# A change to a kernel

A Trainium2 kernel in Tile. Each change is traced through the code before it is run; then its result is given, and at the end why.

## The inputs

From the reference program:

~~~python
D_MODEL = 1024
BATCH = 1
SEQ = 512
DEPTH = 2
GRID_W = 64
CTX_LEN = 256
N_EVEN = (DEPTH + 1) // 2
N_ODD = DEPTH // 2
EPS = 1e-6
ML_HEADS = 4
ML_DK = 64
ML_DV = 128
ML_CHUNK = 64
SC_WIDTH = D_MODEL // 2
CONV_K = 3
HYB_SIZES = (ML_HEADS * ML_DK, ML_HEADS * ML_DK, ML_HEADS * ML_DV, ML_HEADS * ML_DV, 4 * ML_HEADS, SC_WIDTH, SC_WIDTH, SC_WIDTH)
HYB_IN = sum(HYB_SIZES)
HYB_OUT = ML_HEADS * ML_DV + SC_WIDTH
ATT_HEADS = 16
KV_HEADS = 4
HEAD_DIM = 64
ATT_IN = (ATT_HEADS + 2 * KV_HEADS) * HEAD_DIM
Q_BLOCK = 128
ROPE_THETA = 10000.0
MLP_HIDDEN = 4 * D_MODEL
MEM_LEN = 256
ROPE_THETA_2 = 500000.0
MLA_HEADS = 8
MLA_NOPE = 64
MLA_ROPE = 32
MLA_V = 64
MLA_Q_LORA = 384
MLA_KV_LORA = 256
DIFF_HEADS = 8
DIFF_D = 64
DIFF_ROT = DIFF_D // 4
MEM_HEADS = 4
MEM_HD = 128
N_BRANCH = 3
D_FF = 4 * D_MODEL
DEEPNORM_ALPHA = (2 * DEPTH) ** 0.25
DEEPNORM_BETA = (8 * DEPTH) ** -0.25
LN_EPS = 1e-5
MLA_OUT = MLA_HEADS * MLA_V
DIFF_QK = DIFF_HEADS * 2 * DIFF_D
def setup_inputs(seed=0):
    out = dict(first_inputs(seed))
    for name, value in second_inputs(seed + 1).items():
        if name != "x":
            out[name + "_2"] = value
    return out
def setup_inputs(seed=0):
    import zlib
    import numpy as np
    out = dict(_drawn_inputs(seed))
    spreads = {}
    factors = {'mlstm_norm_g': 5.931,
     'q_norm_g': 8.0,
     'k_norm_g': 8.0,
     'b_gate_2': 8.0,
     'mla_q_norm_2': 8.0,
     'mla_kv_norm_2': 8.0,
     'mla_w_uq_2': 3.527,
     'diff_lambda_2': 5.394,
     'diff_subln_2': 8.0}
    for name, (base, spread) in spreads.items():
        noise = np.random.default_rng([zlib.crc32(name.encode()), seed]).standard_normal(out[name].shape)
        drawn = base * np.exp(spread * noise) if base else spread * noise
        out[name] = __import__('jax').numpy.asarray(drawn.astype(out[name].dtype))
    for name, factor in factors.items():
        out[name] = (out[name] * factor).astype(out[name].dtype)
    return out
~~~

## The kernel

This version passes the check below. Parts that the changes do not touch are left out, as marked.

~~~python
import math
from contextlib import ExitStack
import numpy as np
import concourse.bass as bass
import concourse.tile as tile
from concourse import mybir
F32 = mybir.dt.float32
F32R = mybir.dt.float32r
I32 = mybir.dt.int32
AF = mybir.ActivationFunctionType
ALU = mybir.AluOpType
AX = mybir.AxisListType
PSUM = bass.MemoryType.PSUM
DRAM = bass.MemoryType.DRAM
P = 128
# ... lines 16 to 173 left out
def _axial():
# ... lines 175 to 181 left out
    return np.stack([c, s], 1).astype(np.float32)
def host_arrays(i):
# ... lines 184 to 188 left out
    return {
# ... lines 190 to 196 left out
        "cc": np.ascontiguousarray(np.stack([i["c"][0], i["c_ctx"]])),
# ... lines 198 to 259 left out
class Kern:
# ... lines 261 to 274 left out
    def pool(self, es, name, bufs=1, space=None, side=None):
# ... lines 276 to 281 left out
    def t(self, pool, shape, dt=F32, tag=None, bufs=None):
        self.n += 1
        kw = {}
        if bufs is not None:
            kw["bufs"] = bufs
        return pool.tile(shape, dt, tag=tag or f"t{self.n}", name=f"{tag or 't'}_{self.n}", **kw)
# ... lines 288 to 348 left out
        to = self.pos + 1
# ... lines 350 to 466 left out
    def rms_stats(self, s, pp, wk):
# ... lines 468 to 476 left out
        st = self.t(pp, [P, 512], tag="st", bufs=2)
        self.colsum(st, acc, s.n)
        return self.rsqrt(self.meanvar(st[:, :s.n // P], s.n // P, 1024, 1e-6), s.n // P)
    def rms_apply(self, s, r, A, B, pp, wk):
        bc = self.t(pp, [P, 512], tag="st", bufs=2)
        self.bcast(bc, r, s.n // P)
        for b in range(KB):
            x = self.tmp(wk, s.n)
            self.nc.vector.scalar_tensor_tensor(out=x, in0=s.X[:, b, s.sl], scalar=A[:, b:b + 1], in1=bc[:, :s.n], op0=ALU.mult, op1=ALU.mult)
# ... lines 486 to 494 left out
    def ln_part(self, s, g, b_, pp, wk, out=None):
# ... lines 496 to 501 left out
        st = self.t(pp, [P, 512], tag="st", bufs=2)
        self.colsum(st, acc, n)
        mu = self.meanvar(st[:, :n // P], n // P, 1024, 0.0)
        bc = self.t(pp, [P, 512], tag="st", bufs=2)
        self.bcast(bc, mu, n // P)
        acc2 = self.tmp(wk, n, "acc", 2)
        for b in range(KB):
            x = X[:, b, s.sl]
            nc.vector.tensor_tensor(out=x, in0=x, in1=bc[:, :n], op=ALU.subtract)
# ... lines 511 to 514 left out
        st = self.t(pp, [P, 512], tag="st", bufs=2)
        self.colsum(st, acc2, n)
        r = self.rsqrt(self.meanvar(st[:, :n // P], n // P, 1024, 1e-5), n // P)
        bc = self.t(pp, [P, 512], tag="st", bufs=2)
        self.bcast(bc, r, n // P)
        for b in range(KB):
            x = X[:, b, s.sl]
            y = self.tmp(wk, n)
            nc.vector.scalar_tensor_tensor(out=y, in0=x, scalar=g[:, b:b + 1], in1=bc[:, :n], op0=ALU.mult, op1=ALU.mult)
# ... lines 524 to 530 left out
        self.run(self.gemm(outs, w, c0, P, [src(s) for s in streams], ks))
# ... lines 532 to 542 left out
    def mlp(self, n1, n2, L, full, parts, pp, wk, nk, evac, after, mid=None):
# ... lines 544 to 585 left out
    def build(self):
        nc, ctx = self.nc, self.ctx
        self.cp = self.pool(ctx, "const")
        self.sm = self.pool(ctx, "small")
# ... lines 590 to 620 left out
    def layer0(self, es, er):
# ... lines 622 to 625 left out
        with ExitStack() as e1:
# ... lines 627 to 647 left out
            nc.scalar.activation(out=th, in_=cc, func=AF.Tanh, scale=0.5)
# ... lines 649 to 690 left out
        pp = self.pool(es, "ps1", bufs=2, space=PSUM)
# ... lines 692 to 713 left out
    def mixer(self, es, Hx, Hc):
        nc = self.nc
        pm = self.pool(es, "mix")
        pp = self.pool(es, "psm", bufs=2, space=PSUM)
# ... lines 718 to 724 left out
        gp = self.t(rp, [P, 6, 4, 36], tag="gp")
# ... lines 726 to 728 left out
        nc.gpsimd.memset(gp, 0.0)
# ... lines 730 to 734 left out
        def block(w):
            o = [self.t(pp, [P, 512], tag="pc", bufs=1)[:, :TC], self.t(pp, [P, 512], tag="px")]
# ... lines 737 to 741 left out
        for nm, dst, sc in (("hq", q, 0.125), ("hk", k, 1.0)):
            for j in range(2):
                self.run(block(self.weight(f"{nm}{j}")))
                for d, s in parts(dst[:, j, :], self._o):
                    nc.scalar.activation(out=d, in_=s, func=AF.Copy, scale=sc)
# ... lines 747 to 750 left out
        for half in range(2):
            ws = [self.weight(f"hv{half}_0"), self.weight(f"hv{half}_1")]
            for i, (act, sl) in enumerate(tok):
                o = self.t(pp, [P, 512], tag="px")
                self.run(self.gemm_tok(o[:, :264], ws, act, sl, [0, 4]))
                nc.scalar.copy(out=va[:, i, 2 * half:2 * half + 2, 0:128], in_=o[:, 0:256].rearrange("p (h d) -> p h d", h=2))
                nc.vector.tensor_copy(out=gp[:, i, 2 * half, 0:4], in_=o[:, 256:260])
                nc.vector.tensor_copy(out=gp[:, i, 2 * half + 1, 32:36], in_=o[:, 260:264])
# ... lines 759 to 763 left out
        def G():
            for j in range(4):
                for c in block(self.weight(f"ho{j}")):
                    yield c
                for d, s in parts(og[:, j, :], self._o):
                    nc.scalar.activation(out=d, in_=s, func=AF.Tanh, scale=0.5)
# ... lines 770 to 799 left out
        with ExitStack() as e2:
            self.weave(self.mlstm(e2, e_rows, rp, pm, pp, q, kz, va, ktm, gp, og), G(), 1.0)
# ... lines 802 to 806 left out
    def mlstm(self, es, e_rows, rp, pm, pp, q, kz, va, ktm, gp, og):
# ... lines 808 to 812 left out
        def rows(dst, kind, bias):
            for lo, hi, tag in ((0, 2, "ms"), (2, 6, "ms")):
                ps = self.t(pp, [P, 512], tag=tag)
                for i, j in enumerate(range(lo, hi)):
                    o = ps[:R, i * P:(i + 1) * P]
                    self.mm(o, gp[:, j, kind, :], ident, start=True, stop=False)
                    self.mm(o, gp[:, NAT_B[j], kind + 1, :], rev, start=False, stop=True)
# ... lines 820 to 823 left out
        nc.scalar.activation(out=C_, in_=C_, func=AF.Exp, scale=-1.0)
# ... lines 825 to 847 left out
        nc.scalar.activation(out=E_, in_=E_, func=AF.Exp, scale=-1.0)
# ... lines 849 to 874 left out
        st = self.t(pm, [P, 2, 5, 2, 129], tag="st")
        for j in range(5):
            for d in range(2):
# ... lines 878 to 885 left out
                if j == 0:
                    nc.scalar.copy(out=st[:, d, 0].rearrange("p a b -> p (a b)"), in_=ps[:, :258])
                else:
                    for pr in range(2):
                        nc.vector.scalar_tensor_tensor(out=st[:, d, j, pr, :], in0=st[:, d, j - 1, pr, :], scalar=gbc[:, 2 * d + pr, j:j + 1], in1=ps[:, pr * 129:(pr + 1) * 129], op0=ALU.mult, op1=ALU.add)
# ... lines 891 to 907 left out
        for c in range(6):
# ... lines 909 to 914 left out
            for d in range(2):
# ... lines 916 to 939 left out
                for h in range(4):
# ... lines 941 to 943 left out
                    if j > 0:
                        self.mm(o, qe[64 * i:64 * i + 64, pr, :], st[64 * i:64 * i + 64, d, j - 1, pr, :], start=False, stop=True)
# ... lines 946 to 964 left out
    def softmax(self, S, out, scale, ssum):
# ... lines 966 to 969 left out
        if scale != 1.0:
            nc.vector.tensor_scalar(out=nm[:, 1:2], in0=b, scalar1=scale, scalar2=None, op0=ALU.mult)
            b = nm[:, 1:2]
        nc.scalar.activation(out=out, in_=S, func=AF.Exp, bias=b, scale=scale, accum_out=ssum)
# ... lines 974 to 992 left out
    def layer1_kv(self, ea):
# ... lines 994 to 1004 left out
        if True:
            with ExitStack() as e1:
# ... lines 1007 to 1015 left out
                def kproj(j, act, d):
                    o = self.t(pp, [P, 512], tag="px")[:, :d.stop - d.start]
# ... lines 1018 to 1020 left out
                def vproj(i):
                    act, sl = tok[i]
                    o = self.t(pp, [P, 512], tag="px")
# ... lines 1024 to 1026 left out
                tok = [(Hc, slice(0, P)), (Hc, slice(P, 2 * P))] + [(Hx, slice(i * P, (i + 1) * P)) for i in range(4)]
                for j in range(2):
                    kproj(j, Hc, slice(0, TC))
                vproj(0)
                vproj(1)
                for j in range(2):
                    kproj(j, Hx, slice(TC, TA))
                def kprep(j):
                    kf, sq = kfs[j]
                    st = self.t(pp, [P, 512], tag="st", bufs=2)
                    self.colsum(st, sq, TA, self.cs("ind2"))
                    r = self.rsqrt(self.meanvar(st[:, :12], 12, 64, 1e-6), 12)
                    bc = [self.t(pp, [P, 512], tag="st", bufs=2), self.t(pp, [P, 512], tag="bc", bufs=1)]
                    rx = self.t(xp, [P, 12, 64], tag="rx", bufs=1)
                    nc.scalar.copy(out=rx, in_=r.rearrange("p (h o) -> p h o", o=1).to_broadcast([P, 12, 64]))
                    yield
                    for i in range(6):
                        b = bc[i >= 2]
                        i0 = i if i < 2 else i - 2
                        self.mm(b[:, i0 * P:(i0 + 1) * P], rx[:, 2 * i:2 * i + 2, :].rearrange("p h o -> p (h o)"), self.cs("ident"))
                    kg = self.vec("kg")
                    nc.vector.scalar_tensor_tensor(out=kf[:, :TC], in0=kf[:, :TC], scalar=kg, in1=bc[0][:, :TC], op0=ALU.mult, op1=ALU.mult)
                    nc.vector.scalar_tensor_tensor(out=kf[:, TC:], in0=kf[:, TC:], scalar=kg, in1=bc[1], op0=ALU.mult, op1=ALU.mult)
                    self.rope(xp, kf[:, TC:], P, tab[:, 0, :], tab[:, 1, :], mask, kf[:, TC:])
                    for i in range(2):
                        s, hd = slice(64 * i, 64 * i + 64), 2 * j + i
                        o_ = slice(64 - 64 * i, 128 - 64 * i)
                        nc.scalar.copy(out=K2[s, hd, :], in_=kf[s, :])
                        nc.scalar.copy(out=K2[o_, hd, :], in_=kf[s, :])
                        for d, e in ((s, nc.vector), (o_, nc.gpsimd)):
                            e.tensor_tensor(out=K3[d, hd, :], in0=kf[s, :], in1=K2[s, hd, :].bitcast(F32), op=ALU.subtract)
                    yield
                gens = [kprep(0), kprep(1)]
                for i in range(2, 6):
                    vproj(i)
                    next(gens[(i - 2) // 2])
    def layer1_att(self, ea):
        nc = self.nc
        Hx, K2, K3, V, tab, g8 = self.H, self.K2, self.K3, self.V, self.tab, self.g8
        mask = [i ^ 16 for i in range(32)]
        if True:
            op = self.pool(ea, "o1")
            O = (self.t(op, [P, KB, T], F32R, tag="Oh"), self.t(op, [P, KB, T], F32R, tag="Ol"))
            with ExitStack() as e2:
                ap = self.pool(e2, "att1")
                pp = self.pool(e2, "psa", bufs=2, space=PSUM)
                self.mark("l1 att")
                self.att1(ap, pp, O)
        self.O1 = O
        xp = self.er1 = ExitStack()
        xp = self.pool(self.er1, "xmid", side="right")
        X = self.X = self.t(xp, [P, KB, T], tag="X")
        nc.sync.dma_start(out=X, in_=self.xd)
        with ExitStack() as e2:
            nk = self.pool(e2, "nrm1")
            pp = self.pool(e2, "ps2", bufs=6, space=PSUM)
            self.more(e2, 3, "aout")
            AB = self.rms_cols(self.cp, 1, 1)
            full = [Stream(X, Hx, 0, T, "x")]
            parts = [Stream(X, Hx, 0, 256, "x"), Stream(X, Hx, 256, 512, "x")]
            self.mark("aout")
            self.proj8("aout", [(k, k) for k in range(KB)], lambda s: tuple(o_[:, :, s.sl] for o_ in O), full, parts, pp, lambda s, n, o: self.res1(s, n, o, 16),
                       lambda s: self.rms_apply(s, self.rms_stats(s, pp, nk), *AB[0], pp, nk))
    def att1(self, ap, pp, O):
        nc = self.nc
        Hx, K2, K3, V, tab, g8 = self.H, self.K2, self.K3, self.V, self.tab, self.g8
        mask = [i ^ 16 for i in range(32)]
        ident = self.cs("ident")
        N = 64
        W, px, qf, sq, rx, t1, t2, Q = {}, {}, {}, {}, {}, {}, {}, {}
        small = []
        def proj(g, k):
            if k == 0:
                px[g] = self.t(pp, [P, 512], tag="px", bufs=1)
            w = W[g]
            ah, al = Hx
            for x, (a, c) in enumerate(((w[0], ah), (w[0], al), (w[1], ah))):
                self.mm(px[g], a[:, k, :P], c[:, k, :], start=k == 0 and x == 0, stop=k == KB - 1 and x == 2)
        def evac(g):
            qf[g] = self.t(ap, [P, T], tag="qf", bufs=2)
# ... lines 1107 to 1114 stand in the diff
            small.append(lambda: nc.vector.tensor_scalar(out=v, in0=st[:, :8], scalar1=1.0 / 64, scalar2=1e-6, op0=ALU.mult, op1=ALU.add))
            small.extend(ops)
            rx[g] = r
        def spread(g):
# ... lines 1119 to 1126 stand in the diff
            nc.vector.scalar_tensor_tensor(out=qf[g], in0=qf[g], scalar=g8, in1=bc, op0=ALU.mult, op1=ALU.mult)
        def rope1(g):
            t1[g] = self.t(ap, [P, T], tag="rp1", bufs=1)
            t2[g] = self.t(ap, [P, T], tag="rp2", bufs=1)
            nc.vector.stream_shuffle(out=t2[g], in_=qf[g], mask=mask)
            nc.gpsimd.tensor_tensor(out=t2[g], in0=t2[g], in1=tab[:, 1, :], op=ALU.mult)
        def rope2(g):
            nc.vector.tensor_tensor(out=t1[g], in0=qf[g], in1=tab[:, 0, :], op=ALU.mult)
        def rope3(g):
            nc.gpsimd.tensor_tensor(out=qf[g], in0=t1.pop(g), in1=t2.pop(g), op=ALU.add)
        def stack(g, i):
            if i == 0:
                Q[g] = self.t(ap, [P, 2, T], F32R, tag="q2", bufs=2)
            q = Q[g]
            s, o_ = slice(64 * i, 64 * i + 64), slice(64 - 64 * i, 128 - 64 * i)
            nc.scalar.copy(out=q[s, i, :], in_=qf[g][s, :])
            nc.vector.tensor_tensor(out=q[o_, i, :], in0=qf[g][s, :], in1=q[s, i, :].bitcast(F32), op=ALU.subtract)
        def tick(n=1):
            for f in small[:n]:
                f()
            del small[:n]
        S, Pm, nm, ss, pt, os_, ot = {}, {}, {}, {}, {}, {}, {}
        def scores(i):
            b, u = i // 8, i % 4
            S[i] = self.t(pp, [P, 2, 512], tag="s")
            for kk in range(2):
                ks = slice(kk * 384, kk * 384 + 384)
                q = Q[b][:, i // 4 % 2, u * P:(u + 1) * P]
                self.mm(S[i][:, kk, :384], q, K2[:, b // 2, ks], start=True, stop=False)
                self.mm(S[i][:, kk, :384], q, K3[:, b // 2, ks], start=False, stop=True)
        def rowmax(i):
            nm[i] = self.t(self.sm, [P, 2], tag="nm", bufs=4)[:, 0:1]
            nc.vector.tensor_reduce(out=nm[i], in_=S[i][:, :, :384], axis=AX.XY, op=ALU.max, negate=True)
        def exp(i):
            Pm[i] = self.t(ap, [P, TA], tag="P", bufs=3)
            ss[i] = self.t(self.sm, [P, 1], tag="ssum", bufs=4)
            nc.scalar.activation(out=Pm[i].rearrange("p (a b) -> p a b", a=2), in_=S.pop(i)[:, :, :384], func=AF.Exp, bias=nm.pop(i), scale=1.0, accum_out=ss[i])
        def norm(i):
            r = ss.pop(i)
            nc.vector.reciprocal(out=r, in_=r)
            nc.gpsimd.tensor_tensor(out=Pm[i], in0=Pm[i], in1=r.to_broadcast([P, TA]), op=ALU.mult)
        def tr(i, hf):
            if i % 2 == 0:
                pt[i // 2, hf] = [self.t(ap, [P, 3, 256], F32R, tag=f"pt{x}", bufs=4) for x in "hl"]
            us = slice((i % 2) * P, (i % 2) * P + P)
            p = Pm[i] if hf == 0 else Pm.pop(i)
            self.transposed(pp, p[:, hf * 384:hf * 384 + 384], 3, *(x[:, :, us] for x in pt[i // 2, hf]))
        def av(p, hf):
            b, h4 = p // 4, p // 2
            if p % 2 == 0 and hf == 0:
                os_[h4] = self.t(pp, [P, 512], tag="o", bufs=1)
            o = os_[h4][:, (p % 2) * 256:(p % 2) * 256 + 256]
            x2 = pt.pop((p, hf))
            for kb in range(3):
                for x in range(2):
                    self.mm(o, V[:, 3 * hf + kb, b // 2, :], x2[x][:, kb, :], start=hf == 0 and kb == 0 and x == 0, stop=hf == 1 and kb == 2 and x == 1)
        def fin(h4):
            b, hh = h4 // 2, h4 % 2
            o = os_.pop(h4)
            tp = self.t(ap, [64, T], tag="otmp", bufs=1)
            nc.scalar.copy(out=tp, in_=o[64:128, :])
            if hh == 0:
                ot[0] = self.t(ap, [P, T], tag="ot", bufs=1)
            nc.vector.tensor_tensor(out=ot[0][64 * hh:64 * hh + 64, :], in0=o[0:64, :], in1=tp, op=ALU.add)
        for g in range(2):
            W[g] = self.weight(f"aq{g}")
            for k in range(KB):
# ... lines 1194 to 1208 stand in the diff
                b, u = i // 8, i % 8
                g = b + 1
                gq, gp = g < 8, g + 1 < 8
                if i < N:
                    scores(i)
                if 0 <= i - 1 < N:
                    norm(i - 1)
                if i % 4 == 0 and 0 <= i // 4 - 2 < 16:
                    fin(i // 4 - 2)
                if i < N:
                    rowmax(i)
                if u == 0 and gq:
                    evac(g)
                tick()
# ... lines 1223 to 1254 stand in the diff
    def layer1_mlp(self, es):
        nc = self.nc
        X, H = self.X, self.H
        with self.er1:
            pp = self.pool(es, "ps3", bufs=6, space=PSUM)
            wk = self.pool(es, "mlp1")
            self.more(es, 3, "f1_1", "f2_1")
            full = [Stream(X, H, 0, T, "x")]
            parts = [Stream(X, H, 0, 256, "x"), Stream(X, H, 256, 512, "x")]
            def after(s):
                for b in range(KB):
                    self.split(H[0][:, b, s.sl], H[1][:, b, s.sl], X[:, b, s.sl])
            self.mlp("f1", "f2", 1, full, parts, pp, wk, wk, lambda s, n, o, e: self.res1(s, n, o, 40), after, mid=self.second_tables)
            if self.stop == "l1":
                nc.sync.dma_start(out=self.a["out"], in_=X)
    def stack_q(self, q, src):
        nc = self.nc
        for i in range(2):
            s, o_ = slice(64 * i, 64 * i + 64), slice(64 - 64 * i, 128 - 64 * i)
            nc.scalar.copy(out=q[s, i, :], in_=src[s, :])
            nc.vector.tensor_tensor(out=q[o_, i, :], in0=src[s, :], in1=q[s, i, :].bitcast(F32), op=ALU.subtract)
    def second_tables(self):
        nc = self.nc
        with ExitStack() as es:
            wk = self.pool(es, "tab")
            pi = self.t(wk, [P, T], I32, tag="pi")
            pf = self.t(wk, [P, T], tag="pf")
            a = self.t(wk, [P, T], tag="a")
            kk = self.t(wk, [P, T], tag="kk")
            u = self.t(wk, [P, T], tag="u")
            o = self.t(wk, [P, 4, T], tag="o")
            nc.sync.dma_start(out=pi, in_=self.a["pos"].to_broadcast([P, T]))
            nc.vector.tensor_copy(out=pf, in_=pi)
            magic = 12582912.0
            c1 = 6.28125
            c2 = float(np.float32(1.9340515136718750e-03))
            c3 = 2 * math.pi - c1 - c2
            ts = nc.vector.tensor_scalar
            for i in range(2):
                ts(out=a, in0=pf, scalar1=self.cs("inv", 2 * i, 2 * i + 1), scalar2=None, op0=ALU.mult)
                ts(out=kk, in0=a, scalar1=1.0 / (2 * math.pi), scalar2=None, op0=ALU.mult)
                ts(out=kk, in0=kk, scalar1=magic, scalar2=None, op0=ALU.add)
                ts(out=kk, in0=kk, scalar1=-magic, scalar2=None, op0=ALU.add)
                for c in (c1, c2, c3):
                    nc.vector.scalar_tensor_tensor(out=a, in0=kk, scalar=-c, in1=a, op0=ALU.mult, op1=ALU.add)
                for ph in range(2):
                    if ph == 1:
                        ts(out=a, in0=a, scalar1=math.pi / 2, scalar2=None, op0=ALU.add)
                    for sgn, op in ((1.0, ALU.is_gt), (-1.0, ALU.is_lt)):
                        ts(out=u, in0=a, scalar1=sgn * math.pi, scalar2=-sgn * 2 * math.pi, op0=op, op1=ALU.mult)
                        nc.vector.tensor_tensor(out=a, in0=a, in1=u, op=ALU.add)
                    ts(out=u, in0=a, scalar1=3.1415925, scalar2=-3.1415925, op0=ALU.min, op1=ALU.max)
                    nc.scalar.activation(out=o[:, 2 * i + 1 - ph, :], in_=u, func=AF.Sin)
                ts(out=o[:, 2 * i + 1, :], in0=o[:, 2 * i + 1, :], scalar1=self.cs("inv", 2 * i + 1, 2 * i + 2), scalar2=None, op0=ALU.mult)
            ts(out=o[:, 2, :], in0=o[:, 2, :], scalar1=self.cs("inv", 4, 5), scalar2=self.cs("inv", 5, 6), op0=ALU.mult, op1=ALU.add)
            nc.sync.dma_start(out=self.tabs, in_=o)
    def second(self, L):
        nc = self.nc
        H = self.H
        ks = [(k, k) for k in range(KB)]
        with ExitStack() as es:
            with ExitStack() as ep:
                pp = self.pool(ep, "pss", bufs=2, space=PSUM)
                newO = lambda p: [self.t(p, [P, 4, T], F32R, tag=f"O{x}") for x in "hl"]
                er = ep.enter_context(ExitStack())
                with ExitStack() as e1:
                    mp = self.pool(e1, "mla")
                    self.mark(f"s{L} mla proj")
                    st = self.mla_proj(L, mp, pp)
                    mgp = self.pool(es, "mgp", side="right")
                    mg = self.t(mgp, [P, KB, T], tag="mg")
                    lay = self.pool(er, "lay", side="right")
                    O_mla = newO(lay)
                    G = self.gate_pre(L, 0, mg, pp)
                    with ExitStack() as e2:
                        ap = self.pool(e2, "mlaa")
                        self.mark(f"s{L} mla att")
                        self.weave(self.mla_att(L, st, ap, pp, O_mla), G, 0.5)
                lay2 = self.pool(er, "lay2", side="right")
                O_mem = newO(lay2)
# ... lines 1335 to 1374 left out
    def mla_proj(self, L, mp, pp):
# ... lines 1376 to 1382 left out
        with ExitStack() as es:
# ... lines 1384 to 1395 left out
            def proj(j, w=None, sl=slice(0, T)):
                w = w or self.weight(f"c{L}_{j}")
                o = self.t(pp, [P, 512], tag="px")[:, :sl.stop - sl.start]
                self.run(self.gemm([o], w, 0, P, [tuple(h[:, :, sl] for h in H)], [(k, k) for k in range(KB)]))
                nc.scalar.copy(out=cf[:, j, sl], in_=o)
                which = j >= 3
                if j in (0, 3):
                    if sl.start == 0:
                        accs[which] = self.t(cp, [P, T], tag="acc", bufs=2)
                    nc.scalar.activation(out=accs[which][:, sl], in_=o, func=AF.Square)
                else:
                    s = self.t(cp, [P, T], tag="rp2", bufs=1)[:, sl]
                    nc.scalar.activation(out=s, in_=o, func=AF.Square)
                    nc.vector.tensor_tensor(out=accs[which][:, sl], in0=accs[which][:, sl], in1=s, op=ALU.add)
            def stat(which):
                st = self.t(pp, [P, 512], tag="t")
                self.colsum(st, accs[which], T)
                return self.rsqrt(self.meanvar(st[:, :4], 4, 256 if which else 384, 1e-6), 4)
            def apply(which, r):
                bc = self.t(pp, [P, 512], tag="t")
                self.bcast(bc, r, 4)
                for j in ((3, 4) if which else (0, 1, 2)):
                    g = self.vec(f"kvn{L}", j - 3) if which else self.vec(f"qn{L}", j)
                    nc.vector.scalar_tensor_tensor(out=cf[:, j, :], in0=cf[:, j, :], scalar=g, in1=bc, op0=ALU.mult, op1=ALU.mult)
                    self.split(cH[0][:, j, :], cH[1][:, j, :], cf[:, j, :])
            ws = [self.weight(f"c{L}_{j}") for j in range(3)]
            for sl in (slice(0, 256), slice(256, T)):
                for j in range(3):
                    proj(j, ws[j], sl)
            proj(3)
            rq = stat(False)
            proj(4)
            apply(False, rq)
            w = self.weight(f"kpe{L}")
            o = self.t(pp, [P, 512], tag="px")
# ... lines 1431 to 1440 left out
            for j in range(2):
                o = self.t(pp, [P, 512], tag="px")
                self.run(self.gemm([o], w, j * P, P, [cH], q3))
                self.rope(cp, o, P, tab[:, 0, :], tab[:, 1, :], mask, qp[:, j, :])
            rk = stat(True)
            for i in range(2):
                w = self.weight(f"uq{L}_{i}")
                for j in range(2):
                    o = self.t(pp, [P, 512], tag="px")
# ... lines 1450 to 1454 left out
            for j in range(4):
                o = self.t(pp, [P, 512], tag="px")
# ... lines 1457 to 1459 left out
            for i in range(4):
                o = self.t(pp, [P, 512], tag="px")
# ... lines 1462 to 1464 left out
    def mla_att(self, L, st, ap, pp, O):
        nc = self.nc
        qn, qp, kn, K, V = st
        Q = [[self.t(ap, [P, T], F32R, tag=f"Q{e}{x}") for x in "hl"] for e in range(2)]
        scale = 96 ** -0.5
# ... lines 1470 to 1507 left out
        for i in range(n + 4):
            if i < n:
# ... lines 1510 to 1518 left out
                self.softmax(S, Pm, scale, ss)
# ... lines 1520 to 1532 left out
    def gate_pre(self, L, b, mg, pp):
        nc = self.nc
        for n in range(8):
            w = self.weight(f"g{L}_{8 * b + n}")
            o = self.t(pp, [P, 512], tag="px")
            yield from self.gemm([o], w, 0, P, [self.H], [(k, k) for k in range(KB)])
            self.tanh_gate(L, b, n, o, mg[:, n, :])
    def tanh_gate(self, L, b, n, o, dst):
        hb = self.t(self.sm, [P, 1], tag="hb", bufs=2)
        self.nc.vector.tensor_scalar(out=hb, in0=self.vec(f"bg{L}", 8 * b + n), scalar1=0.5, scalar2=None, op0=ALU.mult)
        self.nc.scalar.activation(out=dst, in_=o, func=AF.Tanh, bias=hb, scale=0.5)
    def wb0(self, L, O, mg, pp):
        nc = self.nc
        yield ("need", f"mq{L}")
        for q in range(4):
            w = self.weight(f"wb0_{L}_{q}")
            for i in range(2):
                n = 2 * q + i
                o = self.t(pp, [P, 512], tag="px")
                yield from self.gemm([o], w, i * P, P, [O], [(k, k) for k in range(4)])
                nc.vector.scalar_tensor_tensor(out=mg[:, n, :], in0=mg[:, n, :], scalar=1.0, in1=o, op0=ALU.add, op1=ALU.mult)
    def branch(self, L, b, Os, mg, pp, wk, M=None):
        nc = self.nc
        for q in range(4):
            ts = []
            for i in range(2):
                n = 2 * q + i
                w = self.weight(f"g{L}_{8 * b + n}")
                o = self.t(pp, [P, 512], tag="px")
# ... lines 1562 to 1566 left out
            for i in range(2):
# ... lines 1568 to 1570 left out
                o = self.t(pp, [P, 512], tag="px")
# ... lines 1572 to 1576 left out
                if M:
                    nc.scalar.activation(out=M[0][:, n, :], in_=mg[:, n, :], func=AF.Copy, scale=0.5)
                    nc.vector.scalar_tensor_tensor(out=M[1][:, n, :], in0=mg[:, n, :], scalar=0.5, in1=M[0][:, n, :].bitcast(F32), op0=ALU.mult, op1=ALU.subtract)
    def mem_att(self, L, mp, pp, O):
# ... lines 1581 to 1590 left out
        for h in range(4):
            w = self.weight(f"mq{L}_{h}")
            o = self.t(pp, [P, 512], tag="px")
# ... lines 1594 to 1596 left out
        scale = 128 ** -0.5
# ... lines 1598 to 1620 left out
        for i in range(8 + 3):
            if i < 8:
# ... lines 1623 to 1633 left out
                nc.vector.tensor_scalar(out=nm, in0=nm, scalar1=scale, scalar2=None, op0=ALU.mult)
                Pm = self.t(mp, [P, 2, 256], tag="P", bufs=3)
                for u in range(2):
                    nc.scalar.activation(out=Pm[:, u, :], in_=S[:, u, :], func=AF.Exp, bias=nm[:, u:u + 1], scale=scale, accum_out=ss[:, u:u + 1])
# ... lines 1638 to 1645 left out
    def diff_side(self, L, dp, pp, O_mem, mg):
# ... lines 1647 to 1653 left out
        def qk(h):
# ... lines 1655 to 1659 left out
            for nm in ("dq", "dk"):
                w = self.weight(f"{nm}{L}_{h}")
                o = self.t(pp, [P, 512], tag="px")
# ... lines 1663 to 1676 left out
        def pair(p):
# ... lines 1678 to 1682 left out
            for i in range(4):
                o = self.t(pp, [P, 512], tag="px")
# ... lines 1685 to 1694 left out
    def diff_att(self, L, ap, pp, newO):
# ... lines 1696 to 1707 left out
        scale = 0.125
# ... lines 1709 to 1736 left out
        def stat(h):
            st = self.t(pp, [P, 512], tag="t")
            self.colsum(st, on[h][1], T)
            on[h].append(self.rsqrt(self.meanvar(st[:, :4], 4, 128, 1e-5), 4))
        def fin(h):
            ot, sq, r = on.pop(h)
            bc = self.t(pp, [P, 512], tag="t")
            self.bcast(bc, r, 4)
            nc.vector.scalar_tensor_tensor(out=ot, in0=ot, scalar=sg, in1=bc, op0=ALU.mult, op1=ALU.mult)
# ... lines 1746 to 1748 left out
        for i in range(n + 6):
            if i < n:
# ... lines 1751 to 1762 left out
                for m in range(2):
# ... lines 1764 to 1767 left out
                    self.softmax(S, Pm, scale, ss[:, m:m + 1])
# ... lines 1769 to 1778 left out
                if u == 3:
                    add(i + 4, lambda h=h: stat(h))
# ... lines 1781 to 1808 left out
~~~

## The check

Each version is built for the chip and then run in the instruction-level simulator with its race detector on. The run must end, and the outputs must be finite and agree with the reference within bounds. A version can fail by a data race, a semaphore race, a deadlock, NaN or inf, wrong values, a read of memory that it has not written, or a refusal by the build. The simulator fills memory that was never written with NaN and refuses most reads of bytes that still belong to an earlier tile. Tile gives a tile its slot at its first write; tiles of one tag take their slots in the order in which the code first writes them, while other ready work may be reordered; a deadlock over slots is found when the kernel is built. The race detector takes semaphore waits and drains, with what follows from them, as order. Queue order serves between TensorE's matmuls and transposes, except in the row-tile case below; on another engine it does not order a compute instruction's write after an earlier compute instruction's read, whatever the distance. It also counts as data races, when nothing orders them, two engines on one PSUM bank and 32-partition quadrant, reads included; two matmuls from different row tiles of one tiling mode into one bank and quadrant; and two Pool instructions in which different Q7 cores both read or both write the same 16 partitions, the cores being counted from each operand's start partition. A wait on an engine's compute instruction covers its earlier compute instructions. Most reads of SBUF or PSUM bytes last written under another tensor's name are refused, padding included.

## Change 1, to the kernel above

~~~diff
--- before.py
+++ after.py
@@ -1107,8 +1107,10 @@
             sq[g] = self.t(ap, [P, T], tag="rp1", bufs=1)
             nc.scalar.copy(out=qf[g], in_=px[g])
             nc.scalar.activation(out=sq[g], in_=px.pop(g), func=AF.Square)
-        def stat(g):
-            st = self.t(pp, [P, 512], tag="t")
+        def room(tag):
+            return self.t(pp, [P, 512], tag=tag, bufs=1 if tag == "px" else None)
+        def stat(g, tag="px"):
+            st = room(tag)
             self.colsum(st, sq.pop(g), T, self.cs("ind2"))
             v = self.t(self.sm, [P, 32], F32, tag="var", bufs=2)[:, :8]
             r, ops = self.rsqrt_ops(v, 8)
@@ -1119,8 +1121,8 @@
             r = rx[g]
             rx[g] = self.t(ap, [P, T], tag="rp2", bufs=1)
             nc.scalar.copy(out=rx[g].rearrange("p (h o) -> p h o", o=64), in_=r.rearrange("p (h o) -> p h o", o=1).to_broadcast([P, 8, 64]))
-        def scale(g):
-            bc = self.t(pp, [P, 512], tag="t")
+        def scale(g, tag="px"):
+            bc = room(tag)
             r = rx.pop(g)
             for i in range(4):
                 self.mm(bc[:, i * P:(i + 1) * P], r[:, i * P:(i + 1) * P], ident)
@@ -1194,15 +1196,15 @@
                 proj(g, k)
             if g == 0:
                 evac(0)
-                stat(0)
+                stat(0, "t")
                 tick(len(small))
                 spread(0)
-                scale(0)
-                rope1(0)
-                rope2(0)
-                rope3(0)
-                for i in range(2):
-                    stack(0, i)
+        scale(0, "t")
+        rope1(0)
+        rope2(0)
+        rope3(0)
+        for i in range(2):
+            stack(0, i)
         W[2] = self.weight("aq2")
         with self.tc.manual_schedule():
             for i in range(N + 6):
@@ -1223,32 +1225,34 @@
                 for hf in range(2):
                     if 0 <= i - 2 < N:
                         tr(i - 2, hf)
-                    tick()
+                    tick(2)
                 if i < N:
                     exp(i)
-                if u == 4 and b:
+                if b and (u == 7 or i == N + 5):
                     self.split(O[0][:, b - 1, :], O[1][:, b - 1, :], ot[0], eng=nc.gpsimd)
-                if gp:
-                    proj(g + 1, u)
+                if gq and u == 6:
+                    stack(g, 0)
+                    stack(g, 1)
                 if gq and u == 0:
                     stat(g)
-                if gq and u == 4:
-                    tick(len(small))
-                    spread(g)
+                if gq and u == 3:
+                    scale(g)
+                if gp and u >= 4:
+                    proj(g + 1, 2 * u - 8)
+                    proj(g + 1, 2 * u - 7)
                 if 0 <= i - 4 < N:
                     av((i - 4) // 2, i % 2)
                 if gq and u == 4:
-                    scale(g)
-                if gq and u == 5:
                     rope1(g)
                     rope2(g)
-                if gq and u == 6:
+                if gq and u == 5:
                     rope3(g)
-                    stack(g, 0)
-                    stack(g, 1)
-                if u == 2 and g + 2 < 8:
+                if u == 1 and g + 2 < 8:
                     W[g + 2] = self.weight(f"aq{g + 2}")
                 tick()
+                if gq and u == 2:
+                    tick(len(small))
+                    spread(g)
     def res1(self, s, n, o, c):
         x = s.X[:, n, s.sl]
         self.nc.vector.scalar_tensor_tensor(out=x, in0=o, scalar=self.mods[:, 1, 0, c + n:c + n + 1], in1=x, op0=ALU.mult, op1=ALU.add)
~~~

### Trace

**Step 1. Hunks in order.**
- Hunk 1: adds `room(tag)`. `stat` now takes its `[P, 512]` PSUM tile from tag `px` (bufs 1) by default, or from `t`.
- Hunk 2: `scale` takes `bc` from the same choice of tags.
- Hunk 3 (prologue): `stat(0, "t")` stays in the `g == 0` branch. `scale(0, "t")`, the ropes and `stack(0, i)` move behind `proj(1, k)`.
- Hunk 4 (loop): ticks between transposes become `tick(2)`. The split moves to `u == 7 or i == N + 5`, `stack` to the upper part of `u == 6`, `scale` to `u == 3`, `rope1`/`rope2` stay at `u == 4`, and `rope3` goes to `u == 5`. `proj` becomes two k per trip from `u >= 4`, the weight fetch moves to `u == 1`, and the flush with `spread` to the end of `u == 2`.

**Step 2. PSUM room.** Pool `psa` has bufs 2. Tag `s` is `[P, 2, 512]` fp32, two banks, times 2 is 4 banks. Tags `px` and `o` have bufs 1, one bank each, and `t` has bufs 2, two banks. The total is 8 banks, which is what the PSUM page gives per partition. `room` passes `bufs=1` for `px`, as `proj` does, and None for `t`, which `self.t` drops from `kw`. No bank is added.

**Step 3. Prologue by hand.** `proj(0, 0..7)` fills px[0], then `evac(0)` reads it twice and pops it. `stat(0, "t")` writes `st` in a `t` slot. `tick(len(small))` empties the list, so `v` and `r` exist when `spread(0)` copies `r` into the `rp2` tile.

Then g = 1: `W[1]`, `proj(1, 0)` takes px once evac(0) has read it, and px[1] holds to k = 7. `scale(0, "t")` pops rx[0], which `spread(0)` wrote, and takes the second `t` slot. Could it have hit px[1], still unread? The argument `"t"` closes that. `rope1` allocates `rp1` (sq[0] was last read by `colsum`) and `rp2` (rx[0] was last read by the four matmuls in `scale`), both earlier in the code.

**Step 4. The px chain in the loop, first trips.** The single slot must be handed on in code order without a later reader blocking it.
- i = 0 (u 0, g 1): `evac(1)` reads px[1] on ScalarE. `stat(1)` follows and writes `st` in px. Its first reader is the lambda `in0=st[:, :8]`, run by the final `tick()` of this trip.
- i = 1: 1 + 2 + 2 + 1 = 6 list entries run. i = 2: another 6, then `tick(len(small))` clears the rest and `spread(1)` runs.
- i = 3: `scale(1)` writes `bc` in px, whose former holder `st` was last read at i = 0. The `scalar_tensor_tensor` with `in1=bc` closes `bc` in the same call.
- i = 4: u is 4, `proj(2, 0)` and `proj(2, 1)` take px. `scale` lies one trip before.
- i = 5, 6, 7: k = 2,3; 4,5; 6,7.
- i = 8: `evac(2)` stands near the top and `stat(2)` behind it.

Could a wait cycle arise with PE in order? The px waits at `stat`, `scale` and `proj` each point at ScalarE or VectorE work that stands earlier in the code, and that work needs only earlier work. The order px[g], st, bc, px[g+1] repeats with no overlap, so there is no cycle over slots.

**Step 5. Accumulation in px.** While px[2] is open (i = 4 to 7), does another matmul with start land in that bank? `stat` fires at u 0 and `scale` at u 3 only; `tr` uses `transposed`, whose body is left out, and no slot of px is free for it. `start=k == 0 and x == 0` and `stop=k == KB - 1 and x == 2` are met by k = 2u-8 at u 4 and 2u-7 at u 7. KB is 1024/128 = 8, so all eight are covered.

**Step 6. SBUF tags rp1 and rp2 (bufs 1).** For g = 1: sq[1] takes rp1 at i = 0 and is last read by `colsum` at i = 0; t1 takes rp1 at i = 4 and is read by `rope3` at i = 5; sq[2] comes at i = 8. For rp2: rx is written at i = 2 and read by `scale` at i = 3; t2 is written by `stream_shuffle` at i = 4 and read at i = 5; the next rx is at i = 10. Each successor follows its predecessor's last reader.

**Step 7. stack and Q.** At i = 6 `stack(1, 0)` stands above the other blocks. Is qf[1] finished? `rope3(1)` was issued at i = 5 and is the writer; Tile orders the ScalarE and VectorE reads behind that Pool write. `scores(8)` is the first TensorE reader of Q[1], two trips later. Q[2] at i = 14 takes Q[0]'s slot, last read by `scores(7)`. The last case, g = 7, runs at i = 48 to 55: Q[7] at i = 54, first read by `scores` at i = 56. There `gp` is false, so no `proj(8)`.

**Step 8. ot and the split.** `fin(h4)` runs at i = 4(h4 + 2). For head pair 0 these are i = 8 and 12; the split is now at i = 15 (b 1, u 7), into O[.., 0]. The next `ot` tile arises with `fin(2)` at i = 16, one trip later. So VectorE may wait for the Pool split there, and the split waits only for `fin(1)`. Middle: b = 4, `fin(6)` at 32, `fin(7)` at 36, split at 39. Last: `fin(14)` at 64, `fin(15)` at 68, and `i == N + 5` is 69 with b = 8, inside `range(N + 6)`, so it writes index 7. Indices 0 to 6 come from i = 15, 23, ..., 63. Nothing is missed or doubled.

**Step 9. Weights.** W[3] is fetched at i = 1 instead of i = 2, while W[2] is unread until i = 4. The body of `weight` and its slot count are left out. At either point W[1] is fully read and W[2] is still held through i = 7, so the same two weights are outstanding as at the old line. The last fetch, W[7], is at b = 4, i = 33, before `proj(7, 0)` at b = 5, i = 44.

**Step 10. The small list.** `small` is filled by `stat` alone, and its lambda captures that call's own `st` and `v`. `tick(2)` on a short list slices safely. `rx[g] = r` is set in `stat`, and `spread` reads `r` after the flush, so no unwritten `r` is read whatever the count of `ops` (body left out). The `var` tag has bufs 2 and one use per eight trips.

**Step 11. Engine rules.** No operand changes engine. Pool still touches only SBUF: the split reads `ot`, and `rope3` reads t1 and t2. The readers of px are ScalarE and VectorE, and the PSUM page warns that two engines on one bank and quadrant collide. Tile's hand-over of the one px slot orders `st`'s VectorE read before `bc`'s matmuls.

**Step 12. Weighing.** No fault has been found. The riskiest new access is `scale(g)` and then `proj(g + 1, 0)` in the one px slot; it is closed by `if gq and u == 3` before `if gp and u >= 4`, with the read of `bc` inside `scale`. Second is the later split, closed by the `ot` renewal at i = 16 after i = 15 and by `i == N + 5`. The remaining doubt lies in the unseen `weight` and `transposed`. The forecast is a pass.

Verdict before the run: it passes the check (chance of passing: 88 in 100).

### Result

The version passed the check.

## Why change 1 passed

A near version read memory that it had not written, or went out of bounds:

~~~text
RuntimeError: Attempt to read data for sbuf tensor Oh_1409_9072 (id: 1037) accessed memory that's potentially conflicting with
  - rx_1405_9013 (line 287, 
~~~

From that version to this one:

~~~diff
--- before.py
+++ after.py
@@ -1108,6 +1108,8 @@
             nc.scalar.copy(out=qf[g], in_=px[g])
             nc.scalar.activation(out=sq[g], in_=px.pop(g), func=AF.Square)
-        def stat(g):
-            st = self.t(pp, [P, 512], tag="px", bufs=1)
+        def room(tag):
+            return self.t(pp, [P, 512], tag=tag, bufs=1 if tag == "px" else None)
+        def stat(g, tag="px"):
+            st = room(tag)
             self.colsum(st, sq.pop(g), T, self.cs("ind2"))
             v = self.t(self.sm, [P, 32], F32, tag="var", bufs=2)[:, :8]
@@ -1120,6 +1122,6 @@
             rx[g] = self.t(ap, [P, T], tag="rp2", bufs=1)
             nc.scalar.copy(out=rx[g].rearrange("p (h o) -> p h o", o=64), in_=r.rearrange("p (h o) -> p h o", o=1).to_broadcast([P, 8, 64]))
-        def scale(g):
-            bc = self.t(pp, [P, 512], tag="px", bufs=1)
+        def scale(g, tag="px"):
+            bc = room(tag)
             r = rx.pop(g)
             for i in range(4):
@@ -1195,13 +1197,13 @@
             if g == 0:
                 evac(0)
-                stat(0)
+                stat(0, "t")
                 tick(len(small))
                 spread(0)
-                scale(0)
-                rope1(0)
-                rope2(0)
-                rope3(0)
-                for i in range(2):
-                    stack(0, i)
+        scale(0, "t")
+        rope1(0)
+        rope2(0)
+        rope3(0)
+        for i in range(2):
+            stack(0, i)
         W[2] = self.weight("aq2")
         with self.tc.manual_schedule():
@@ -1227,5 +1229,5 @@
                 if i < N:
                     exp(i)
-                if u == 7 and b:
+                if b and (u == 7 or i == N + 5):
                     self.split(O[0][:, b - 1, :], O[1][:, b - 1, :], ot[0], eng=nc.gpsimd)
                 if gq and u == 6:
~~~

The place that could most easily have broken is the late split, the only printed writer of `O`. `N` is 64 and the loop is `range(N + 6)`, so i ends at 69, where b = 8 and u = 5. Under `u == 7` alone the splits run at i = 15, 23, 31, 39, 47, 55 and 63 and write indices 0 to 6. Index 7 needs b = 8 and u = 7, which would be i = 71. `if b and (u == 7 or i == N + 5)` adds i = 69, after `fin(15)` at i = 68, and writes index 7 from the last `ot`.

The near version had `if u == 7 and b`. Its message says a read of `Oh` touched bytes conflicting with an `rx` tile. That tile is likely the one in `kprep` with `tag="rx"`, since `rx[g]` in `att1` carries `tag="rp2"`. The reader is likely `proj8("aout", ...)`, which takes all of `O`. The rule, that most reads of bytes last written under another tensor's name are refused, comes from the check's text. The pre-change kernel split at `u == 4`, reached at i = 68 after `fin(15)` in the same trip, so it was protected.

The trace in hindsight. The forecast was right. Step 8 decided it: it ran the split through 15, 23, ..., 63 to 69 and found index 7 written from `ot` after `fin(15)`. The recount agrees: b is 8 and u is 5 at i = 69. One detail is false: step 1 says that `rope1`/`rope2` stay at `u == 4`, but the diff moves them there from `if gq and u == 5`; the later steps use the new place, so the forecast does not hang on it. The pass settles, for the simulator only, the px hand-over of step 4 and the doubts left on `weight` and `transposed`, whose bodies are left out (steps 5 and 9); `ops` in step 10 is also left out. Nothing here was run on a chip.

To carry over. When a per-group block in a pipelined loop moves to a later trip of the group, run the last, shortened group by hand: check that its index is still reached, or the last slice of the output stays unwritten.
